# A change to a kernel

A Trainium2 kernel in Tile. Each change is traced through the code before it is run; then its result is given, and at the end why.

## The inputs

From the reference program:

~~~python
D_MODEL = 1024
BATCH = 1
SEQ = 256
DEPTH = 2
EPS = 1e-6
MLA_HEADS = 8
MLA_Q_LORA = 256
MLA_KV_LORA = 128
MLA_NOPE = 128
MLA_ROPE = 64
MLA_V = 128
MLA_QK = MLA_NOPE + MLA_ROPE
MLA_IN = MLA_Q_LORA + MLA_KV_LORA + MLA_ROPE
ROPE_THETA = 10000.0
Q_BLOCK = 128
MLSTM_HEADS = 8
MLSTM_V = D_MODEL // MLSTM_HEADS
MLSTM_QK = MLSTM_V // 2
MLSTM_QK_TOT = MLSTM_HEADS * MLSTM_QK
MLSTM_V_TOT = MLSTM_HEADS * MLSTM_V
MLSTM_IN = 2 * MLSTM_QK_TOT + MLSTM_V_TOT + D_MODEL + 2 * MLSTM_HEADS
MLSTM_CHUNK = 64
CONV_W = 4
GATE_CAP = 15.0
D_FF = 7 * D_MODEL // 2
N_EXPERTS = 8
TOP_K = 2
N_EVEN = (DEPTH + 1) // 2
N_ODD = DEPTH // 2
kernel_name = 'hybrid_mla_mlstm_moe_trunk'
~~~

The reference program's inputs, by name, type and shape:

~~~text
x: float32 [1, 256, 1024]
positions: int32 [1, 256]
norm_mix: float32 [2, 1024]
norm_ffn: float32 [2, 1024]
final_norm: float32 [1024]
mla_w_in: float32 [1, 1024, 448]
mla_q_norm: float32 [1, 256]
mla_w_qb: float32 [1, 256, 1536]
mla_kv_norm: float32 [1, 128]
mla_w_kvb: float32 [1, 128, 2048]
mla_w_out: float32 [1, 1024, 1024]
mlstm_w_in: float32 [1, 1024, 3088]
mlstm_conv_w: float32 [1, 4, 1024]
mlstm_conv_b: float32 [1, 1024]
mlstm_gate_b: float32 [1, 16]
mlstm_head_norm: float32 [1, 1024]
mlstm_w_out: float32 [1, 1024, 1024]
ffn_w_gate: float32 [1, 1024, 3584]
ffn_w_up: float32 [1, 1024, 3584]
ffn_w_down: float32 [1, 3584, 1024]
moe_router: float32 [1, 1024, 8]
moe_w_gate: float32 [1, 8, 1024, 3584]
moe_w_up: float32 [1, 8, 1024, 3584]
moe_w_down: float32 [1, 8, 3584, 1024]
~~~

## The kernel

This version passes the check below. Parts that the changes do not touch are left out, as marked.

~~~python
from contextlib import ExitStack
from functools import partial
import numpy as np
import concourse.bass as bass
import concourse.tile as tile
from concourse import mybir
from concourse.masks import make_identity
from concourse._compat import with_exitstack
F32 = mybir.dt.float32
F32R = mybir.dt.float32r
BF16 = mybir.dt.bfloat16
I32 = mybir.dt.int32
AF = mybir.ActivationFunctionType
OP = mybir.AluOpType
AX = mybir.AxisListType
P = 128
S = 256
NT = S // P
D = 1024
KB = D // P
EPS = 1e-6
HEADS = 8
Q_LORA, KV_LORA, NOPE, ROPE, VD = 256, 128, 128, 64, 128
QK = NOPE + ROPE
MLA_IN = Q_LORA + KV_LORA + ROPE
DFF = 3584
NCH = DFF // 512
NE = 8
MASKED = -1e30
SHIFT = 1000.0
TWO_PI = 6.283185307179586
NB_RAW = 9
NB_HI = 4
NB_LO = 4
AHEAD = 3
WARM1 = 8
WARM2 = 2
FIRST = 2
SECOND = 3
T_LAG = 2
START0 = 5
START1 = 1
START2 = 6
START3 = 2
START4 = 4
EARLY = (4, 0, 0), (4, 0, 1), (0, 0, 0), (0, 0, 1)
def _parts_of_two_pi():
    parts, rest = [], TWO_PI
    for bits in (8, 8, 8):
        m, e = np.frexp(rest)
        piece = float(np.ldexp(np.floor(m * 2**bits), e - bits))
        parts.append(piece)
        rest -= piece
    parts.append(float(np.float32(rest)))
    return parts
@with_exitstack
def trunk(ctx: ExitStack, tc: tile.TileContext, out, rope_inv, x, positions, norm_mix, norm_ffn,
          final_norm, mla_w_in, mla_q_norm, mla_w_qb, mla_kv_norm, mla_w_kvb, mla_w_out, mlstm_w_in,
          mlstm_conv_w, mlstm_conv_b, mlstm_gate_b, mlstm_head_norm, mlstm_w_out, ffn_w_gate,
          ffn_w_up, ffn_w_down, moe_router, moe_w_gate, moe_w_up, moe_w_down):
    nc = tc.nc
    one = ctx.enter_context(tc.tile_pool(name="one", bufs=1))
    weights = ctx.enter_context(tc.tile_pool(name="weights", bufs=1))
    big = ctx.enter_context(tc.tile_pool(name="big", bufs=1))
    work = ctx.enter_context(tc.tile_pool(name="work", bufs=2))
    psum = ctx.enter_context(tc.tile_pool(name="psum", bufs=1, space=bass.MemoryType.PSUM))
    count = [0]
    def uniq(name):
        count[0] += 1
        return f"{name}_{count[0]}"
    def const(shape, dtype, name):
        return one.tile(shape, dtype, name=name, tag=name)
    def bigt(shape, dtype, name):
        return big.tile(shape, dtype, name=uniq(name), tag="big", bufs=6)
    SHARED = {"lat": "hid", "qr": "act", "rope_u": "ye_hi", "rope_v": "ye_lo", "pr": "act", "pT": "hid",
              "conv": "hid", "qks": "act", "y": "hid",
              "pack0": "hT_hi", "pack1": "hT_lo", "pack2": "ye_hi", "pos_i": "oh", "pos_f": "oh", "ang": "ohT", "turns": "ohT",
              "rows": "hT_hi", "rb": "oh", "g_rows": "oh", "nM": "ye_hi", "gr": "ohT", "Mr": "ohT"}
    def tmp(shape, dtype, name):
        tag = SHARED.get(name, name)
        return work.tile(shape, dtype, name=uniq(name), tag=tag, bufs={"act": 3, "junk": 1}.get(tag, 2))
    def ps(tag, shape, dtype=F32):
        return psum.tile(shape, dtype, name=uniq("ps_" + tag), tag=tag, bufs=4)
    def load(src, shape, key=None):
        if key in early:
            return early.pop(key)
        n = int(np.prod(shape[1:]))
        t = weights.tile([P, 2048], F32, name=uniq("raw"), tag="raw", bufs=NB_RAW)
        v = t[:, :n]
        if len(shape) == 3:
            v = v.rearrange("p (k c) -> p k c", k=shape[1])
        nc.sync.dma_start(v, src)
        return v
    early = {}
    held = []
    def load_early(src, key):
        early[key] = bigt([P] + list(src.shape[1:]), F32, "early")
        nc.gpsimd.dma_start(early[key], src)
    class Stream:
        def __init__(self):
            self.items, self.ready, self.later, self.at = [], [], [], 0
        def piece(self, src, shape, use, after=None, key=None):
            raw = []
            def get(j):
                if not raw:
                    raw.append(load(src, shape, key))
                v = raw[0]
                return split(v[:, 2 * j:2 * j + 2] if shape[1] == 4 else v[:, j])
            self.items.append((lambda: get(0), lambda w: use(0, w), None))
            self.items.append((lambda: get(1), lambda w: use(1, w), after))
        def fill(self, upto):
            while len(self.ready) < upto and self.at + len(self.ready) < len(self.items):
                self.ready.append(self.items[self.at + len(self.ready)][0]())
        def soon(self, n, f):
            self.later.append([n, f])
        def run(self):
            while self.at < len(self.items):
                self.fill(AHEAD + 1)
                _, use, after = self.items[self.at]
                use(self.ready.pop(0))
                self.at += 1
                for entry in list(self.later):
                    entry[0] -= 1
                    if entry[0] == 0:
                        self.later.remove(entry)
                        entry[1]()
                if after:
                    after()
    def split(v, sub=nc.vector):
        shape = list(v.shape)
        n = int(np.prod(shape[1:]))
        hi = weights.tile([P, 1024], F32R, name=uniq("whi"), tag="whi", bufs=NB_HI)[:, :n]
        lo = weights.tile([P, 1024], F32R, name=uniq("wlo"), tag="wlo", bufs=NB_LO)[:, :n]
        if len(shape) == 3:
            hi = hi.rearrange("p (k c) -> p k c", k=shape[1])
            lo = lo.rearrange("p (k c) -> p k c", k=shape[1])
        with ExitStack() as order:
            if held:
                for ins in held.pop(0):
                    order.enter_context(tc.issue_after(ins))
            nc.scalar.copy(hi, v)
            if sub:
                sub.tensor_sub(lo, v, hi.bitcast(F32))
        return hi, lo
    def mm3(o, l, r, start, stop):
        nc.tensor.matmul(o, l[0], r[0], start=start, stop=False)
        nc.tensor.matmul(o, l[0], r[1], start=False, stop=False)
        nc.tensor.matmul(o, l[1], r[0], start=False, stop=stop)
    def cols(w):
        return w.rearrange("(k p) c -> p k c", p=P)
# ... lines 151 to 156 left out
    PACKS = [("pack0", [(norm_mix[0:1].rearrange("l (b p) -> (l b) p", p=P), 8)]),
             ("pack1", [(mla_q_norm.rearrange("l (b p) -> (l b) p", p=P), 2), (mla_kv_norm, 1)]),
             ("pack2", [(norm_ffn.rearrange("l (b p) -> (l b) p", p=P), 16),
                        (norm_mix[1:2].rearrange("l (b p) -> (l b) p", p=P), 8),
                        (mlstm_conv_w.rearrange("o w (b p) -> (o w b) p", p=P), 32),
                        (mlstm_conv_b.rearrange("o (b p) -> (o b) p", p=P), 8),
                        (mlstm_head_norm.rearrange("o (b p) -> (o b) p", p=P), 8)])]
    NCOL = 83
    COL_MIX0, COL_Q, COL_KV, COL_FFN, COL_MIX1, COL_CW, COL_CB, COL_HN = 0, 8, 10, 11, 27, 35, 67, 75
    packs = []
    def load_pack(i, queue):
        name, parts = PACKS[i]
        n = sum(rows for _, rows in parts)
        pack = tmp([n, P], F32, name)
        at_row = 0
        for src, rows in parts:
            queue.dma_start(pack[at_row:at_row + rows], src)
            at_row += rows
        packs.append((pack, n))
    load_pack(0, nc.scalar)
    pos_i = tmp([NT, P], I32, "pos_i")
    nc.gpsimd.dma_start(pos_i, positions.rearrange("o (b p) -> (o b) p", p=P))
    inv = const([P, ROPE // 2], F32, "inv")
    nc.scalar.dma_start(inv, rope_inv.to_broadcast([P, ROPE // 2]))
# ... lines 181 to 188 left out
    nc.sync.dma_start(raw_g, cols(mlstm_w_in[0])[:, :, 3072:3088])
    wr = const([P, KB, NE], F32, "wr")
    nc.sync.dma_start(wr, cols(moe_router[0]))
    filler = const([P, 512], BF16, "filler")
    nc.vector.memset(filler, 1.0)
    def keep_warm(n):
        p = ps("b", [P, 512])
        for _ in range(n):
            nc.tensor.matmul(p, filler[:, :P], filler, start=True, stop=True)
# ... lines 198 to 219 left out
    slots = const([P, S], F32, "slots")
    nc.gpsimd.iota(slots, pattern=[[1, S]], base=-int(SHIFT), channel_multiplier=0,
                   allow_small_or_imprecise_dtypes=True)
    earlier = const([P, NE, NE], F32, "earlier")
    nc.gpsimd.memset(earlier, 1.0)
    nc.gpsimd.affine_select(out=earlier, in_=earlier, compare_op=OP.is_gt, fill=0.0, base=0,
                            pattern=[[1, NE], [-1, NE]], channel_multiplier=0)
    R = 32 + HEADS
    gg = const([P, NT, R], F32, "gg")
# ... lines 229 to 234 left out
    def to_columns(i, c0):
        pack, n = packs[i]
        p = ps("b", [P, n])
        nc.tensor.transpose(p, pack, ident[:n, :n])
        nc.vector.tensor_copy(col[:, c0:c0 + n], p)
    def gain(i):
        return col[:, i:i + 1]
    def rsqrt_steps(ssq, scales, name):
        n = ssq.shape[1]
        v = tmp([P, n], F32, name + "_v")
        y = tmp([P, n], F32, name + "_y")
# ... lines 246 to 252 left out
        if n <= NT:
            steps.append(partial(nc.vector.tensor_scalar, v, v, -0.5, None, op0=OP.mult))
        for _ in range(3):
            if n <= NT:
# ... lines 257 to 265 left out
    def rsqrt(ssq, scales, name):
        y, steps = rsqrt_steps(ssq, scales, name)
        for step in steps:
            step()
        return y
    def square_sum(src, acc):
        junk = tmp([P, 1024], BF16, "junk")[:, :int(np.prod(src.shape[1:]))]
        nc.scalar.activation(junk, src, AF.Square, accum_out=acc)
    class Turned:
        def __init__(self, gain0):
            self.gain0, self.p = gain0, {}
        def turn(self, b, h):
            for k in range(4 * h, 4 * h + 4):
                if b == 0 and k % 2 == 0:
                    self.p[k // 2] = ps("a", [P, 2, S])
                nc.tensor.transpose(self.p[k // 2][:, k % 2, b * P:(b + 1) * P], xs[:, b, k * P:(k + 1) * P], ident)
        def parts(self, h):
            if h == 0:
                self.pair = bigt([P, KB, S], F32R, "xT_hi"), bigt([P, KB, S], F32R, "xT_lo")
            for k in (4 * h, 4 * h + 2, 4 * h + 1, 4 * h + 3):
                last = gain_split(self.pair[0][:, k:k + 1], self.pair[1][:, k:k + 1], self.p[k // 2][:, k % 2:k % 2 + 1],
                           self.gain0 + k)
            held[:] = [[(), last], [(), held[-1] if held else (), last, last]][h]
        def done(self, b, h):
            if h == 1:
                for bb in range(NT):
                    self.turn(bb, b)
                self.parts(b)
            if (b, h) == (1, 1):
                self.ssq = tmp([P, NT], F32, "turned_s")
                for bb in range(NT):
                    square_sum(xs[:, bb], self.ssq[:, bb:bb + 1])
        def rsqrt(self, name):
            return rsqrt(self.ssq, [(0, NT, D)], name)
    def gain_split(hi, lo, t, i):
        n = t.shape[1]
        for j in range(n):
            first = nc.scalar.activation(hi[:, j], t[:, j], AF.Copy, scale=gain(i + j))
            second = nc.vector.scalar_tensor_tensor(lo[:, j], t[:, j], gain(i + j), hi[:, j].bitcast(F32),
                                                    op0=OP.mult, op1=OP.subtract)
        return first.ins, second.ins
    def tok(pair, k, b):
        return pair[0][:, k, b * P:(b + 1) * P], pair[1][:, k, b * P:(b + 1) * P]
    def at(pair, *idx):
        return pair[0][idx], pair[1][idx]
    def add_to_x(p, b, h):
        nc.vector.tensor_add(xs[:, b, h * 512:(h + 1) * 512], p, xs[:, b, h * 512:(h + 1) * 512])
    def in_order():
        return tc.manual_schedule(engines={nc.tensor.engine, nc.vector.engine, nc.scalar.engine})
    class Out:
        def __init__(self, w, done=None):
            self.w, self.done = w, done
            self.acc = {(b, h): ps("b", [P, 512]) for b in range(NT) for h in range(2)}
        def rows(self, i, pair, then=None):
            raw = load(cols(self.w)[:, 2 * i:2 * i + 2], [P, 2, D])
            wps = [split(raw[:, kk]) for kk in range(2)]
# ... lines 322 to 334 left out
    def rope_steps(dst, src, cb, sb, n, on=nc.vector):
        H = ROPE // 2
        cb = cb[:, None, :].to_broadcast([P, n, H])
        sb = sb[:, None, :].to_broadcast([P, n, H])
        steps = []
        for half, cu, cv, op in ((slice(0, H), cb, sb, on.tensor_sub), (slice(H, ROPE), sb, cb, on.tensor_add)):
            u = tmp([P, HEADS, H], F32, "rope_u")[:, :n]
            v = tmp([P, HEADS, H], F32, "rope_v")[:, :n]
            steps += [partial(on.tensor_mul, u, src[:, :, :H], cu),
                      partial(on.tensor_mul, v, src[:, :, H:], cv),
                      partial(op, dst[:, :, half], u, v)]
        return steps
    def rope(*args):
        for f in rope_steps(*args):
            f()
    first = ExitStack()
    first.enter_context(in_order())
    to_columns(0, 0)
    pos_f = tmp([NT, P], F32, "pos_f")
    nc.vector.tensor_copy(pos_f, pos_i)
    posp = ps("b", [P, NT])
    pos = const([P, NT], F32, "pos")
    ssq = tmp([P, NT], F32, "mix0_s")
    x_p = [ps("a", [P, 2, S]) for _ in range(KB // 2)]
    for b in range(NT):
# ... lines 360 to 362 left out
        if b == 0:
            nc.tensor.transpose(posp, pos_f, ident[:NT, :NT])
            nc.vector.tensor_copy(pos, posp)
        keep_warm((START1, START2)[b])
    ang = tmp([P, NT, ROPE // 2], F32, "ang")
    turns = tmp([P, NT, ROPE // 2], F32, "turns")
    magic = 1.5 * 2.0**23
    sin = const([P, NT, ROPE // 2], F32, "sin")
    cos = const([P, NT, ROPE // 2], F32, "cos")
    steps = [partial(nc.vector.tensor_scalar, ang[:, b], inv, pos[:, b:b + 1], None, op0=OP.mult) for b in range(NT)]
    steps += [partial(nc.vector.tensor_scalar, turns, ang, 1.0 / TWO_PI, magic, op0=OP.mult, op1=OP.add),
             partial(nc.vector.tensor_scalar, turns, turns, magic, None, op0=OP.subtract)]
    for part in _parts_of_two_pi():
        steps.append(partial(nc.vector.scalar_tensor_tensor, ang, turns, -part, ang, op0=OP.mult, op1=OP.add))
    steps += [partial(nc.vector.tensor_scalar, ang, ang, TWO_PI / 2, -TWO_PI / 2, op0=OP.min, op1=OP.max),
              partial(nc.vector.scalar_tensor_tensor, turns, ang, -1.0, ang, op0=OP.mult, op1=OP.max)]
    rx, more = rsqrt_steps(ssq, [(0, NT, D)], "mix0")
    steps += more
    def step(n=1):
        for _ in range(min(n, len(steps))):
            steps.pop(0)()
    aT = bigt([P, KB, S], F32R, "xT_hi"), bigt([P, KB, S], F32R, "xT_lo")
    def x_block(k):
        gain_split(aT[0][:, k:k + 1], aT[1][:, k:k + 1], x_p[k // 2][:, k % 2:k % 2 + 1], COL_MIX0 + k)
        step(2)
# ... lines 388 to 390 left out
    def in_split(i, sub=nc.vector):
        w = split(raw_in[i // 2][:, 2 * (i % 2):2 * (i % 2) + 2], sub)
        step(2)
        return w
    def in_products(i, w, b):
        for l, r in ((0, 0), (1, 0), (0, 1)):
            for kk in range(2):
                k = 2 * i + kk
                nc.tensor.matmul(proj[b][:, :MLA_IN], aT[l][:, k, b * P:(b + 1) * P], w[r][:, kk],
                                 start=k + l + r == 0, stop=k == KB - 1 and r == 1)
    def q_split(k, half, sub=nc.vector):
        return split(raw_qb[k][:, half * 4 * QK:(half + 1) * 4 * QK], sub)
    QSUB = nc.gpsimd, nc.gpsimd
    w_in = [in_split(0)]
    x_block(4)
    w_in.append(in_split(1))
    for k in (6, 5, 7):
        x_block(k)
    for i in range(2, 4):
        w_in.append(in_split(i, nc.gpsimd if i == 3 else nc.vector))
    for b in range(NT):
        in_products(0, w_in[0], b)
    to_columns(1, 8)
    wq_first = [q_split(0, 0, QSUB[0])]
    step(len(steps))
    nc.scalar.activation(sin, ang, AF.Sin)
    nc.scalar.activation(cos, turns, AF.Sin, scale=-1.0, bias=half_pi)
    for b in range(NT):
        in_products(1, w_in[1], b)
    wq_first.append(q_split(1, 0, QSUB[1]))
    for b in range(NT):
        in_products(2, w_in[2], b)
# ... lines 423 to 426 left out
    def lat_squares(b):
        square_sum(proj[b][:, :Q_LORA], ssq[:, b:b + 1])
        square_sum(proj[b][:, Q_LORA:Q_LORA + KV_LORA], ssq[:, NT + b:NT + b + 1])
    lat_p = [ps("a", [P, 2, S]) for _ in range(2)]
    lats = []
    for b in range(NT):
        in_products(3, w_in[3], b)
        lat = tmp([P, 512], F32, "lat")
        lats.append(lat)
        (nc.vector.tensor_copy, nc.scalar.copy)[b](lat[:, :MLA_IN], proj[b][:, :MLA_IN])
        if b == 0:
            lat_squares(b)
    for b in range(NT):
        lat = lats[b]
        nc.vector.tensor_copy(lat[:, 448:], proj[b][:, 384:448])
        for k in range(3):
            nc.tensor.transpose(lat_p[k % 2][:, k // 2, b * P:(b + 1) * P], lat[:, k * P:(k + 1) * P], ident)
        keep_warm((START3, START4)[b])
    by_two = [P, 2, NT]
    ssq2 = ssq.rearrange("p (a b) -> p a b", b=NT)
    r, more = rsqrt_steps(ssq, [(0, NT, Q_LORA), (NT, 2 * NT, KV_LORA)], "lat")
    r2 = r.rearrange("p (a b) -> p a b", b=NT)
    steps += [partial(nc.vector.tensor_mul, ssq2, ssq2, rx2[:, None, :].to_broadcast(by_two))] + more
# ... lines 450 to 458 left out
    def lat_block(k):
        gain_split(cT_hi[:, k:k + 1], cT_lo[:, k:k + 1], lat_p[k % 2][:, k // 2:k // 2 + 1], COL_Q + k)
# ... lines 461 to 467 left out
    def q_rotary(wq4, b):
        p = ps("a", [P, 4, ROPE])
        for k in range(2):
            mm3(p, tok(cT, k, b), at(wq4[k], slice(None), slice(None), slice(NOPE, QK)), k == 0, k == 1)
        return p
    def by_head(wq):
        return [tuple(w.rearrange("p (h c) -> p h c", h=4) for w in wk) for wk in wq]
    qr_first = [q_rotary(by_head(wq_first), b) for b in range(NT)]
    rows = tmp([P, 2, S], F32, "rows")
    rows_p = ps("b", [P, 2, S])
    for a in range(2):
        for b in range(NT):
            nc.tensor.matmul(rows_p[:, a, b * P:(b + 1) * P], r[:, 2 * a + b:2 * a + b + 1].to_broadcast([P, P]), ident,
                             start=True, stop=True)
    nc.scalar.activation(rows[:, 0], rows_p[:, 0], AF.Copy, scale=scale)
    nc.scalar.copy(rows[:, 1], rows_p[:, 1])
    first.close()
    to_columns(2, 11)
    rq = rows[:, 0][:, None, :].to_broadcast([P, 2, S])
    rkv = rows[:, 1][:, None, :].to_broadcast([P, 2, S])
    rot = bigt([P, HEADS // 2 + 2, S], F32, "rot")
    qrT, krT = rot[:, :HEADS // 2], rot[:, HEADS // 2:]
    nc.gpsimd.memset(krT, 0.0)
    def rotary_key():
        kr_p = ps("b", [P, S])
        for b in range(NT):
            kr = tmp([P, 2, ROPE], F32, "kr")
            cx = tmp([P, 2, ROPE // 2], F32, "cx")
            for i, table in enumerate((cos, sin)):
                nc.vector.tensor_scalar(cx[:, i], table[:, b], rx[:, b:b + 1], None, op0=OP.mult)
            rope(kr, lats[b][:, 384:].rearrange("p (n c) -> p n c", n=2), cx[:, 0], cx[:, 1], 2)
            nc.tensor.transpose(kr_p[:, b * P:(b + 1) * P], kr, ident)
        nc.scalar.copy(krT[:ROPE, 0], kr_p[:ROPE])
        nc.scalar.copy(krT[ROPE:, 1], kr_p[ROPE:])
    vt = bigt([P, NT, D], F32, "vt")
    probs, outs = [], []
    def attend(h, pr, q, k):
        s = ps("b", [P, 3, P])
        sf = s.rearrange("p a c -> p (a c)")
# ... lines 507 to 514 left out
        for b in range(NT):
            blk = slice(b, 2 * b + 1)
            nc.vector.tensor_reduce(nm[:, b:b + 1], s[:, blk], axis=AX.XY, op=OP.max, negate=True)
            nc.scalar.activation(pr[:, blk], s[:, blk], AF.Exp, bias=nm[:, b:b + 1], accum_out=sm[:, b:b + 1])
        nc.vector.reciprocal(sm, sm)
        for b in range(NT):
            blk = slice(b, 2 * b + 1)
            nc.vector.tensor_scalar(pr[:, blk], pr[:, blk], sm[:, b:b + 1], None, op0=OP.mult)
    def heads_out(h2):
        o = ps("a", [P, 2, S])
        for j in range(2):
            h = 2 * h2 + j
            t = ps("a", [P, 3, P])
            for i in range(3):
                nc.tensor.transpose(t[:, i], probs[h][:, i], ident)
            pT = tmp([P, 3, P], F32, "pT")
            nc.vector.tensor_copy(pT, t)
            nc.tensor.matmul(o[:, j], vt[:, 0, h * VD:(h + 1) * VD], pT[:, 0:2], start=True, stop=False)
            nc.tensor.matmul(o[:, j, P:], vt[:, 1, h * VD:(h + 1) * VD], pT[:, 2], start=False, stop=True)
        hi = tmp([P, 2, S], F32R, "hT_hi")
        lo = tmp([P, 2, S], F32R, "hT_lo")
        nc.scalar.copy(hi, o)
        nc.vector.tensor_sub(lo, o, hi.bitcast(F32))
        return hi, lo
    for half in range(2):
# ... lines 540 to 545 left out
        for b in range(NT):
            p = q_rotary(wq4, b) if half else qr_first[b]
            qr = tmp([P, 4, ROPE], F32, "qr")
            rope(qr, p, cq[:, b, 0], cq[:, b, 1], 4)
            qrs.append(qr)
        for h in range(hs, hs + 4, 2):
            p = ps("a", [P, 2, S])
# ... lines 553 to 570 left out
        for b in range(NT):
# ... lines 572 to 574 left out
            nc.scalar.copy(qrT[:, 2 * half:2 * half + 2, b * P:(b + 1) * P], t)
        pr4 = bigt([P, 4, 3, P], F32, "pr")
        for h in range(hs, hs + 4):
            if half and h % 2 == 0:
                outs.append(heads_out(h // 2 - 2))
            probs.append(pr4[:, h - hs])
            attend(h, probs[h], qT[:, h - hs], kT[:, h - hs])
    x_ffn = Turned(COL_FFN)
    out_mla = Out(mla_w_out[0], x_ffn.done)
    for h2 in range(HEADS // 2):
        if h2 >= 2:
            outs.append(heads_out(h2))
        if h2:
            out_mla.rows(h2 - 1, outs[h2 - 1])
    with in_order():
        out_mla.rows(HEADS // 2 - 1, outs[-1])
    class Chunk:
        def __init__(self, aT, r, nb, wg, wu, wd, c, down, before):
            self.nb, self.wd, self.c, self.down = nb, wd, c, down
            self.hid = []
            act = []
            for which, w in enumerate((wg, wu)):
                p = [ps("a", [P, 512]) for _ in range(nb)]
                for i in range(2):
                    raw = load(cols(w)[:, 4 * i:4 * i + 4, c * 512:(c + 1) * 512], [P, 4, 512])
                    for k2 in range(2):
                        wp = split(raw[:, 2 * k2:2 * k2 + 2])
                        for b in range(nb):
                            for kk in range(2):
                                k = 4 * i + 2 * k2 + kk
                                mm3(p[b], tok(aT, k, b), at(wp, slice(None), kk), k == 0, k == KB - 1)
                for b in range(nb):
                    if which == 0:
                        a = tmp([P, 512], F32, "act")
                        nc.scalar.activation(a, p[b], AF.Silu, scale=r[:, b:b + 1])
                        act.append(a)
                    else:
                        hid = tmp([P, 512], F32, "hid")
                        nc.vector.scalar_tensor_tensor(hid, p[b], r[:, b:b + 1], act[b], op0=OP.mult, op1=OP.mult)
                        self.hid.append(hid)
                if which == 0 and before:
                    before.transposed()
        def transposed(self, tags=("hT_hi", "hT_lo")):
            self.parts = parts = []
            for b in range(self.nb):
                t = ps("a", [P, 4, P])
                for j in range(4):
                    nc.tensor.transpose(t[:, j], self.hid[b][:, j * P:(j + 1) * P], ident)
                hi = tmp([P, 4, P], F32R, tags[0])
                lo = tmp([P, 4, P], F32R, tags[1])
                nc.scalar.copy(hi, t)
                nc.vector.tensor_sub(lo, t, hi.bitcast(F32))
                parts.append((hi, lo))
        def finish(self, i):
            k = 4 * self.c + 2 * i
            raw = load(cols(self.wd)[:, k:k + 2], [P, 2, D])
            self.down(self.c, i, self.parts, [split(raw[:, kk]) for kk in range(2)])
    aT = x_ffn.pair
    r = x_ffn.rsqrt("ffn0")
    acc_ffn = {}
    x_mix = Turned(COL_MIX1)
    def dense_down(c, i, parts, wps):
        final = c == NCH - 1 and i == 1
        order = [(kk, h, b) for kk in range(2) for h in range(2) for b in range(NT)]
        if final:
            order.sort(key=lambda o: o[1:])
        for kk, h, b in order:
            first = c == 0 and i + kk == 0
            if first:
                acc_ffn[b, h] = ps("b", [P, 512])
            mm3(acc_ffn[b, h], at(parts[b], slice(None), 2 * i + kk),
                at(wps[kk], slice(None), slice(h * 512, h * 512 + 512)), first, final and kk == 1)
            if final and kk == 1:
                add_to_x(acc_ffn[b, h], b, h)
                x_mix.done(b, h)
    last = None
    for c in range(NCH):
        ch = Chunk(aT, r, NT, ffn_w_gate[0], ffn_w_up[0], ffn_w_down[0], c, dense_down, last)
        if last:
            last.finish(0)
            if c == NCH - 1:
                ch.transposed(("ye_hi", "ye_lo"))
            last.finish(1)
        last = ch
    last.finish(0)
    with in_order():
        last.finish(1)
    aT = x_mix.pair
    w1 = mlstm_w_in[0]
    wg = weights.tile([P, KB, 2, 2 * HEADS], F32R, name=uniq("whi"), tag="whi", bufs=NB_HI)
    nc.scalar.copy(wg[:, :, 0], raw_g)
    nc.vector.tensor_sub(wg[:, :, 1], raw_g, wg[:, :, 0].bitcast(F32))
    qk = bigt([P, KB, S], F32, "qk")
    def by_channel(piece):
        p2 = [ps("a", [P, 2, S]) for _ in range(2)]
        for i in range(2):
            raw = load(cols(w1)[:, 4 * i:4 * i + 4, piece * 512:(piece + 1) * 512], [P, 4, 512])
            for k2 in range(2):
                wp = split(raw[:, 2 * k2:2 * k2 + 2])
                for j in range(4):
                    for kk in range(2):
                        k = 4 * i + 2 * k2 + kk
                        mm3(p2[j // 2][:, j % 2], at(wp, slice(None), kk, slice(j * P, (j + 1) * P)),
                            at(aT, slice(None), k), k == 0 and j % 2 == 0, k == KB - 1 and j % 2 == 1)
        return p2
    def convolved(c, p):
        src = tmp([P, S], F32, "qks")
        nc.vector.tensor_mul(src, p, rb)
        cv = tmp([P, S], F32, "conv")
        nc.scalar.activation(cv, src, AF.Identity, scale=gain(COL_CW + 3 * 8 + c), bias=gain(COL_CB + c))
        on = nc.vector
        for d in range(1, 4):
            on.scalar_tensor_tensor(cv[:, d:], src[:, :S - d], gain(COL_CW + (3 - d) * 8 + c), cv[:, d:],
                                    op0=OP.mult, op1=OP.add)
        nc.scalar.activation(qk[:, c], cv, AF.Silu)
    pq = by_channel(0)
    rx = x_mix.rsqrt("mix1")
    rb_p = ps("b", [P, S])
    for b in range(NT):
        nc.tensor.matmul(rb_p[:, b * P:(b + 1) * P], rx[:, b:b + 1].to_broadcast([P, P]), ident, start=True, stop=True)
    rb = tmp([P, S], F32, "rb")
    nc.scalar.copy(rb, rb_p)
    G = 2 * HEADS
    rows_p = ps("b", [2 * G, S])
    for k in range(KB):
        for n in range(2):
            nc.tensor.matmul(rows_p, wg[:, k].rearrange("p a c -> p (a c)"), aT[n][:, k],
                             start=k + n == 0, stop=k == KB - 1 and n == 1)
    g_rows = tmp([2 * G, S], F32, "g_rows")
    nc.vector.tensor_copy(g_rows, rows_p)
    gl = const([P, NT, G], F32, "gl")
    gates_p = ps("b", [P, NT, 2, G])
    for b in range(NT):
        nc.tensor.transpose(gates_p[:, b].rearrange("p a c -> p (a c)"), g_rows[:, b * P:(b + 1) * P], ident[:2 * G, :2 * G])
    nc.vector.tensor_copy(gl, gates_p[:, :, 0])
    nc.vector.tensor_add(gl, gl, gates_p[:, :, 1])
    for b in range(NT):
        nc.vector.scalar_tensor_tensor(gl[:, b], gl[:, b], rx[:, b:b + 1], gate_b, op0=OP.mult, op1=OP.add)
    nc.scalar.activation(gl, gl, AF.Tanh, scale=1.0 / 15.0)
    nc.vector.tensor_scalar(gl, gl, 15.0, None, op0=OP.mult)
    lf = const([P, NT, HEADS], F32, "lf")
    nc.scalar.activation(lf, gl[:, :, HEADS:], AF.Exp, scale=-1.0)
    nc.scalar.activation(lf, lf, AF.Ln, bias=1.0)
    Fp = ps("b", [P, NT, HEADS])
    nc.tensor.matmul(Fp[:, 0], upto, lf[:, 0], start=True, stop=True)
    nc.tensor.matmul(Fp[:, 1], ones, lf[:, 0], start=True, stop=False)
    nc.tensor.matmul(Fp[:, 1], upto, lf[:, 1], start=False, stop=True)
# ... lines 722 to 726 left out
    for b in range(NT):
        nc.tensor.transpose(gp[:, b * P:(b + 1) * P], gg[:, b], ident)
    gr = tmp([R, S], F32, "gr")
    nc.vector.tensor_copy(gr, gp)
    Mr = tmp([R, S], F32, "Mr")
    nc.vector.tensor_tensor_scan(Mr, gr, gr, 0.0, op0=OP.max, op1=OP.max)
    nM = tmp([R, 3, P], F32R, "nM")
    for blocks, src in ((slice(0, 2), Mr), (slice(2, 3), Mr[:, P:])):
        n = src.shape[1] // P
        src = src.rearrange("p (a c) -> p a c", a=n)
        nc.vector.tensor_scalar(nM[:, blocks], src, -1.0, None, op0=OP.mult)
        nc.vector.scalar_tensor_tensor(nM[32:, blocks], src[32:], -1.0, nM[32:, blocks].bitcast(F32),
                                       op0=OP.mult, op1=OP.subtract)
    Mp = ps("b", [P, NT, HEADS])
    for b in range(NT):
        nc.tensor.transpose(Mp[:, b], Mr[:HEADS, b * P:(b + 1) * P], ident[:HEADS, :HEADS])
    floor = const([P, NT, HEADS], F32, "floor")
    nc.vector.tensor_sub(floor, nF, Mp)
# ... lines 745 to 747 left out
    def by_token(c0):
        pv = [ps("a", [P, 512]) for _ in range(NT)]
        for i in range(2):
            raw = load(cols(w1)[:, 4 * i:4 * i + 4, c0:c0 + 512], [P, 4, 512])
            for k2 in range(2):
                wp = split(raw[:, 2 * k2:2 * k2 + 2])
                for b in range(NT):
                    for kk in range(2):
                        k = 4 * i + 2 * k2 + kk
                        mm3(pv[b], tok(aT, k, b), at(wp, slice(None), kk), k == 0, k == KB - 1)
        return pv
    vx = bigt([P, NT, HEADS, VD + 1], F32, "vx")
    nc.gpsimd.memset(vx[:, :, :, VD:], 1.0)
    for piece in range(2):
        pv = by_token(1024 + piece * 512)
        if piece == 0:
            for c in range(4):
                convolved(4 + c, pq[c // 2][:, c % 2])
        else:
            nc.scalar.activation(floor, floor, AF.Exp)
        for b in range(NT):
            nc.scalar.activation(vx[:, b, 4 * piece:4 * piece + 4, :VD], pv[b].rearrange("p (h c) -> p h c", h=4),
                                 AF.Copy, scale=rx[:, b:b + 1])
    wts = [bigt([P, 4, 3, P], F32, "wts") for _ in range(2)]
    for h in range(HEADS):
        e = ps("b", [P, 3, P])
        ef = e.rearrange("p a c -> p (a c)")
        nc.tensor.matmul(ef, identb, masks.rearrange("p a c -> p (a c)"), start=True, stop=False)
        nc.tensor.matmul(ef, pick[:, h:h + 1].to_broadcast([R, P]), nM.rearrange("p a c -> p (a c)"),
                         start=False, stop=True)
        ex = tmp([P, 3, P], F32, "pr")
        nc.scalar.activation(ex[:, 0:2], e[:, 0:2], AF.Exp, bias=gg[:, 0, h:h + 1])
        nc.scalar.activation(ex[:, 2], e[:, 2], AF.Exp, bias=gg[:, 1, h:h + 1])
        s = ps("b", [P, 3, P])
        part = slice((h % 2) * 64, (h % 2) * 64 + 64)
        qh, kh = qk[part, h // 2], qk[part, 4 + h // 2]
        nc.tensor.matmul(s[:, 0:2], kh[:, :P], qh, start=True, stop=True)
        nc.tensor.matmul(s[:, 2], kh[:, P:], qh[:, P:], start=True, stop=True)
        nc.vector.scalar_tensor_tensor(wts[h // 4][:, h % 4], s, 0.125, ex, op0=OP.mult, op1=OP.mult)
    hm = []
    den = tmp([P, NT * HEADS], F32, "den")
    hsq = tmp([P, NT * HEADS], F32, "hsq")
    for h in range(HEADS):
        wt = wts[h // 4][:, h % 4]
        n = ps("b", [P, NT, VD + 1])
        nc.tensor.matmul(n[:, 0], wt[:, 0], vx[:, 0, h], start=True, stop=True)
        nc.tensor.matmul(n[:, 1], wt[:, 1], vx[:, 0, h], start=True, stop=False)
        nc.tensor.matmul(n[:, 1], wt[:, 2], vx[:, 1, h], start=False, stop=True)
        dh = den[:, 2 * h:2 * h + 2]
        nc.vector.scalar_tensor_tensor(dh, n[:, :, VD], -1.0, floor[:, :, h], op0=OP.mult, op1=OP.max)
        nc.vector.tensor_tensor(dh, n[:, :, VD], dh, op=OP.max)
        for b in range(NT):
            square_sum(n[:, b, :VD], hsq[:, 2 * h + b:2 * h + b + 1])
        hm.append(wt[:, 0:2])
        nc.vector.tensor_copy(hm[h], n[:, :, :VD])
    nc.vector.reciprocal(den, den)
    nc.vector.tensor_mul(hsq, hsq, den)
    nc.vector.tensor_mul(hsq, hsq, den)
    r = rsqrt(hsq, [(0, NT * HEADS, VD)], "head")
    nc.vector.tensor_mul(r, r, den)
    og = bigt([P, NT, D], F32, "og")
    for piece in range(2):
        pv = by_token(2048 + piece * 512)
        for b in range(NT):
            nc.scalar.activation(og[:, b, piece * 512:(piece + 1) * 512], pv[b], AF.Sigmoid, scale=rx[:, b:b + 1])
    for e, c, i in EARLY[:3]:
        load_early(cols(moe_w_down[0, e])[:, 4 * c + 2 * i:4 * c + 2 * i + 2], (e, c, i))
    xT = {}
    x_gain = bigt([P, NT, D], F32, "x_gain")
    ssq_h = const([P, 2, NT], F32, "ssq_h")
    lg = const([P, NT, NE], F32, "lg")
    lg_p = []
    gt = const([P, NT, NE, NE], F32, "gt")
    eq = const([P, NT, NE, NE], F32, "eq")
    rank = const([P, NT, NE], F32, "rank")
    sel = const([P, NT, NE], BF16, "sel")
    slot = const([P, NT, NE], F32, "slot")
    gains = []
    for h in range(2):
        gains.append(tmp([P, 512], F32, ("ye_hi", "ye_lo")[h]))
        nc.gpsimd.dma_start(gains[h], norm_ffn[1:2, h * 512:(h + 1) * 512].to_broadcast([P, 512]))
    def times_gain(b, h):
        part = slice(h * 512, (h + 1) * 512)
        nc.vector.tensor_mul(x_gain[:, b, part], xs[:, b, part], gains[h])
    def square(b, h):
        square_sum(xs[:, b, h * 512:(h + 1) * 512], ssq_h[:, h, b:b + 1])
    def transposed(b, h):
        t = ps("a", [P, 4, P])
        for j in range(4):
            nc.tensor.transpose(t[:, j], xs[:, b, (4 * h + j) * P:(4 * h + j + 1) * P], ident)
        xT[b, h] = tmp([P, 4, P], F32, "hid" if b and h else "act")
        nc.scalar.copy(xT[b, h], t)
    def logits(b, h):
        if not h:
            lg_p.append(ps("a", [P, NE]))
        for j in range(4):
            k = 4 * h + j
            nc.tensor.matmul(lg_p[b], xT[b, h][:, j], wr[:, k], start=k == 0, stop=k == KB - 1)
    def compare(b):
        full = [P, NE, NE]
        other = lg[:, b][:, None, :].to_broadcast(full)
        mine = lg[:, b][:, :, None].to_broadcast(full)
        nc.vector.tensor_copy(lg[:, b], lg_p[b])
        nc.vector.tensor_tensor(gt[:, b], other, mine, op=OP.is_gt)
        nc.vector.tensor_tensor(eq[:, b], other, mine, op=OP.is_equal)
        nc.vector.tensor_mul(eq[:, b], eq[:, b], earlier)
    def to_router(b, h):
        if h == 0:
            square(b, h)
            times_gain(b, h)
        elif b == 0:
            transposed(0, 0)
            transposed(1, 0)
            square(0, 1)
        else:
            transposed(0, 1)
            logits(0, 0)
            transposed(1, 1)
            logits(1, 0)
            logits(0, 1)
            times_gain(0, 1)
            times_gain(1, 1)
            square(1, 1)
            logits(1, 1)
    nc.vector.tensor_mul(wr, wr, col[:, COL_FFN + KB:COL_FFN + 2 * KB][:, :, None].to_broadcast([P, KB, NE]))
    out_mlstm = Out(mlstm_w_out[0], to_router)
    before = None
    for h2 in range(HEADS // 2):
        t = ps("a", [P, 2, S])
        y = tmp([P, 2, NT, VD], F32, "y")
        for j in range(2):
            h = 2 * h2 + j
            for b in range(NT):
                nc.vector.scalar_tensor_tensor(y[:, j, b], hm[h][:, b], r[:, 2 * h + b:2 * h + b + 1],
                                               og[:, b, h * VD:(h + 1) * VD], op0=OP.mult, op1=OP.mult)
                nc.tensor.transpose(t[:, j, b * P:(b + 1) * P], y[:, j, b], ident)
        hi = tmp([P, 2, S], F32R, "hT_hi")
        lo = tmp([P, 2, S], F32R, "hT_lo")
        gain_split(hi, lo, t, COL_HN + 2 * h2)
        if before:
            out_mlstm.rows(h2 - 1, before)
        before = hi, lo
    tokens, act, hid, hT, acc, frow = {}, {}, {}, {}, {}, []
    def expert_chunk(e, c):
        chunk = slice(c * 512, (c + 1) * 512)
        for w, after in ((moe_w_gate, gated), (moe_w_up, upped)):
            p = []
            for i in range(2):
                moe.piece(cols(w[0, e])[:, 4 * i:4 * i + 4, chunk], [P, 4, 512], partial(inner, e, i, p),
                          partial(after, e, c, p) if i else None)
    def inner(e, i, p, j, w):
        if i + j == 0:
            p.append(ps("a", [P, 512]))
        xg = tokens[e][0]
        for kk in range(2):
            k = 4 * i + 2 * j + kk
            mm3(p[0], (xg[:, 0, k], xg[:, 1, k]), at(w, slice(None), kk), k == 0, k == KB - 1)
    def gated(e, c, p):
        act[e, c] = tmp([P, 512], F32, "act")
        nc.scalar.activation(act[e, c], p[0], AF.Silu, scale=tokens[e][2])
        if c == 3 and e + 1 < NE:
            oh = one_hot(e + 1, 0)
            pair = bigt([P, 2, KB, P], F32R, "xg")
            for k4 in range(2):
                moe.soon(2 + 2 * k4, partial(gather, oh, pair, k4))
            moe.soon(6, lambda: tokens.update({e + 1: (pair, by_slot(oh, F32R), scales(oh))}))
        elif c == 3:
            frow.append(bigt([P, D], F32, "frow"))
            nc.gpsimd.dma_start(frow[0], final_norm[None, :].to_broadcast([P, D]))
    def upped(e, c, p):
        h = tmp([P, 512], F32, "hid")
        nc.vector.scalar_tensor_tensor(h, p[0], tokens[e][2], act.pop((e, c)), op0=OP.mult, op1=OP.mult)
        def transposed():
            t = ps("a", [P, 4, P])
            for j in range(4):
                nc.tensor.transpose(t[:, j], h[:, j * P:(j + 1) * P], ident)
            hi = tmp([P, 4, P], F32R, "hT_hi")
            lo = tmp([P, 4, P], F32R, "hT_lo")
            nc.scalar.copy(hi, t)
            nc.vector.tensor_sub(lo, t, hi.bitcast(F32))
            hT[e, c] = hi, lo
        moe.soon(T_LAG, transposed)
    def expert_down(e, c):
        for i in range(2):
            moe.piece(cols(moe_w_down[0, e])[:, 4 * c + 2 * i:4 * c + 2 * i + 2], [P, 2, D], partial(outer, e, c, i),
                      partial(summed, e) if i and c == NCH - 1 else None, (e, c, i))
    def outer(e, c, i, j, w):
        k = 2 * i + j
        for h in range(2):
            if c + k == 0:
                acc[h] = ps("b", [P, 512])
            mm3(acc[h], at(hT[e, c], slice(None), k), at(w, slice(None), slice(h * 512, h * 512 + 512)),
                c + k == 0, c == NCH - 1 and k == 3)
    def summed(e):
        ye = []
        for h in range(2):
            hi = tmp([P, 512], F32R, "ye_hi")
            nc.scalar.copy(hi, acc[h])
            ye.append([hi])
        for h in range(2):
            lo = tmp([P, 512], F32R, "ye_lo")
            nc.vector.tensor_sub(lo, acc[h], ye[h][0].bitcast(F32))
            ye[h].append(lo)
        for h in range(2):
            for b in range(NT):
                if e + 1 < NE:
                    moe.soon(1 + h, partial(scatter, e, h, b, ye[h]))
                else:
                    scatter(e, b, h, ye[b])
    def scatter(e, h, b, ye):
        ohT = tokens[e][1]
        p = ps("b", [P, 512])
        for n, part in enumerate(ye):
            nc.tensor.matmul(p, ohT[:, b * P:(b + 1) * P], part, start=n == 0, stop=n == 1)
        xo = xs[:, b, h * 512:(h + 1) * 512]
        nc.vector.scalar_tensor_tensor(xo, p, cw[:, b, e:e + 1], xo, op0=OP.mult, op1=OP.add)
    moe = Stream()
    for e in range(NE):
        for c in range(NCH):
            expert_chunk(e, c)
            if e + c:
                expert_down(*((e, c - 1) if c else (e - 1, NCH - 1)))
    expert_down(NE - 1, NCH - 1)
    for e, c, i in EARLY[3:]:
        load_early(cols(moe_w_down[0, e])[:, 4 * c + 2 * i:4 * c + 2 * i + 2], (e, c, i))
    region = ExitStack()
    region.enter_context(in_order())
    out_mlstm.rows(HEADS // 2 - 1, before, partial(moe.fill, FIRST))
    keep_warm(WARM1)
    for b in range(NT):
        compare(b)
    nc.vector.tensor_add(gt, gt, eq)
    nc.vector.tensor_reduce(rank, gt, axis=AX.X, op=OP.add)
    nc.vector.tensor_scalar(sel, rank, 2.0, None, op0=OP.is_lt)
    pp = ps("a", [P, 3, NE])
    nc.tensor.matmul(pp[:, 0], beforeb, sel[:, 0], start=True, stop=True)
    nc.tensor.matmul(pp[:, 1], onesb, sel[:, 0], start=True, stop=False)
# ... lines 985 to 988 left out
    nc.vector.scalar_tensor_tensor(slot, sel, -SHIFT, pp[:, 0:2], op0=OP.mult, op1=OP.add)
    is1 = const([P, NT, NE], F32, "is1")
    is2 = const([P, NT, NE], F32, "is2")
    top = const([P, 2, NT], F32, "top")
    tt = const([P, NT, NE], F32, "tt")
    cw = const([P, NT, NE], F32, "cw")
    most = const([P, 1], F32, "most")
    over = const([1, 1], I32, "over")
    def two_best():
        nc.vector.tensor_scalar(is2, rank, 1.0, None, op0=OP.is_equal)
        nc.vector.tensor_reduce(top[:, 0], lg, axis=AX.X, op=OP.max)
        nc.vector.tensor_mul(tt, lg, is2)
        nc.vector.tensor_reduce(most, pp[:, 2], axis=AX.X, op=OP.max)
        nc.vector.tensor_reduce(top[:, 1], tt, axis=AX.X, op=OP.add)
    def their_weights():
        nc.vector.tensor_sub(top[:, 1], top[:, 1], top[:, 0])
        nc.vector.tensor_scalar(is1, rank, 0.0, None, op0=OP.is_equal)
        nc.vector.tensor_scalar(over, most[0:1], float(P), None, op0=OP.is_gt)
        nc.vector.tensor_mul(top[:, 1], top[:, 1], r)
        nc.scalar.activation(top[:, 0], top[:, 1], AF.Sigmoid, scale=-1.0)
        nc.scalar.activation(top[:, 1], top[:, 1], AF.Sigmoid)
    def combine_weights():
        for b in range(NT):
            nc.vector.tensor_scalar(cw[:, b], is1[:, b], top[:, 0, b:b + 1], None, op0=OP.mult)
        for b in range(NT):
            nc.vector.scalar_tensor_tensor(cw[:, b], is2[:, b], top[:, 1, b:b + 1], cw[:, b], op0=OP.mult, op1=OP.add)
    def one_hot(e, base):
        oh = tmp([P, NT, P], F32, "oh")
        for b in range(NT):
            nc.vector.tensor_scalar(oh[:, b], slots[:, base:base + P], slot[:, b, e:e + 1], None, op0=OP.is_equal)
        return oh
    def by_slot(oh, dtype):
        ohT = tmp([P, S], dtype, "ohT")
        t = ps("a", [P, S])
        for b in range(NT):
            nc.tensor.transpose(t[:, b * P:(b + 1) * P], oh[:, b], ident)
        nc.scalar.copy(ohT, t)
        return ohT
    def scales(oh):
        p = ps("a", [P, 1])
        for b in range(NT):
            nc.tensor.matmul(p, oh[:, b], r[:, b:b + 1], start=b == 0, stop=b == NT - 1)
        scale = tmp([P, 1], F32, "scale")
        nc.vector.tensor_copy(scale, p)
        return scale
    def gathered(oh, k4):
        t = ps("a", [P, 4, P])
        for b in range(NT):
            for j in range(4):
                k = 4 * k4 + j
                nc.tensor.matmul(t[:, j], x_gain[:, b, k * P:(k + 1) * P], oh[:, b],
                                 start=b + j == 0, stop=b == NT - 1 and j == 3)
        return t
    def gather(oh, pair, k4):
        t = gathered(oh, k4)
        hi, lo = pair[:, 0, 4 * k4:4 * k4 + 4], pair[:, 1, 4 * k4:4 * k4 + 4]
        nc.scalar.copy(hi, t)
        nc.vector.tensor_sub(lo, t, hi.bitcast(F32))
    oh = one_hot(0, 0)
    ssq = tmp([P, NT], F32, "moe_s")
    nc.vector.tensor_add(ssq, ssq_h[:, 0], ssq_h[:, 1])
# ... lines 1050 to 1052 left out
    for k4 in range(2):
        gather(oh, pair, k4)
    tokens[0] = pair, by_slot(oh, F32R), scales(oh)
    moe.soon(1, two_best)
    moe.soon(2, their_weights)
# ... lines 1058 to 1062 left out
    with tc.If(rv > 0):
        for e in range(NE):
            oh = one_hot(e, P)
            ohT, scale = by_slot(oh, F32), scales(oh)
            for k4 in range(2):
                nc.vector.tensor_copy(xg[:, 4 * k4:4 * k4 + 4], gathered(oh, k4))
            acc = [ps("b", [P, 512]) for _ in range(2)]
            for c in range(NCH):
                gu = []
                for w in (moe_w_gate[0, e], moe_w_up[0, e]):
                    p = ps("a", [P, 512])
                    for i in range(2):
                        raw = load(cols(w)[:, 4 * i:4 * i + 4, c * 512:(c + 1) * 512], [P, 4, 512])
                        for kk in range(4):
                            nc.tensor.matmul(p, xg[:, 4 * i + kk], raw[:, kk], start=i + kk == 0, stop=i + kk == 4)
                    gu.append(p)
                a = tmp([P, 512], F32, "act")
                nc.scalar.activation(a, gu[0], AF.Silu, scale=scale)
                hid = tmp([P, 512], F32, "hid")
                nc.vector.scalar_tensor_tensor(hid, gu[1], scale, a, op0=OP.mult, op1=OP.mult)
                t = ps("a", [P, 4, P])
                for j in range(4):
                    nc.tensor.transpose(t[:, j], hid[:, j * P:(j + 1) * P], ident)
                hT = tmp([P, 4, P], F32, "hT_hi")
                nc.vector.tensor_copy(hT, t)
                for i in range(2):
# ... lines 1089 to 1094 left out
            for h in range(2):
                ye = tmp([P, 512], F32, "ye_hi")
                nc.scalar.copy(ye, acc[h])
                for b in range(NT):
                    p = ps("a", [P, 512])
                    nc.tensor.matmul(p, ohT[:, b * P:(b + 1) * P], ye, start=True, stop=True)
                    xo = xs[:, b, h * 512:(h + 1) * 512]
                    nc.vector.scalar_tensor_tensor(xo, p, cw[:, b, e:e + 1], xo, op0=OP.mult, op1=OP.add)
# ... lines 1103 to 1117 left out
_INS = ["x", "positions", "norm_mix", "norm_ffn", "final_norm", "mla_w_in", "mla_q_norm", "mla_w_qb",
# ... lines 1119 to 1121 left out
def kernel(**inputs):
# ... lines 1123 to 1128 left out
    args = {"rope_inv": nc.dram_tensor("rope_inv_dram", inv.shape, F32, kind="ExternalInput").ap()}
    for name in _INS:
        a = np.ascontiguousarray(inputs[name])
        arrays[f"{name}_dram"] = a
        args[name] = nc.dram_tensor(f"{name}_dram", a.shape, mybir.dt.from_np(a.dtype), kind="ExternalInput").ap()
    args["out"] = nc.dram_tensor("out_dram", (1, S, D), F32, kind="ExternalOutput").ap()
    with tile.TileContext(nc) as tc:
        trunk(tc, **args)
    r = run(nc, [arrays], core_ids=[0])
    return r.results[0]["out_dram"]
~~~

## The check

Each version is built for the chip and then run in the instruction-level simulator with its race detector on. The run must end, and the outputs must be finite and agree with the reference within bounds. A version can fail by a data race, a semaphore race, a deadlock, NaN or inf, wrong values, a read of memory that it has not written, or a refusal by the build. The simulator fills memory that was never written with NaN and refuses most reads of bytes that still belong to an earlier tile. Tile gives a tile its slot at its first write; tiles of one tag take their slots in the order in which the code first writes them, while other ready work may be reordered; a deadlock over slots is found when the kernel is built.

## Change 1, to the kernel above

~~~diff
--- before.py
+++ after.py
@@ -29,7 +29,8 @@
 MASKED = -1e30
 SHIFT = 1000.0
 TWO_PI = 6.283185307179586
-NB_RAW = 9
+JUNK = "hT_lo"
+NB_RAW = 10
 NB_HI = 4
 NB_LO = 4
 AHEAD = 3
@@ -43,7 +44,7 @@
 START2 = 6
 START3 = 2
 START4 = 4
-EARLY = (4, 0, 0), (4, 0, 1), (0, 0, 0), (0, 0, 1)
+EARLY = (4, 0, 0), (4, 0, 1), (0, 1, 1), (6, 0, 0)
 def _parts_of_two_pi():
     parts, rest = [], TWO_PI
     for bits in (8, 8, 8):
@@ -72,13 +73,13 @@
         return one.tile(shape, dtype, name=name, tag=name)
     def bigt(shape, dtype, name):
         return big.tile(shape, dtype, name=uniq(name), tag="big", bufs=6)
-    SHARED = {"lat": "hid", "qr": "act", "rope_u": "ye_hi", "rope_v": "ye_lo", "pr": "act", "pT": "hid",
+    SHARED = {"lat": "hid", "qr": "act", "rope_u": "hT_hi", "rope_v": "hT_lo", "pr": "act", "pT": "hid",
               "conv": "hid", "qks": "act", "y": "hid",
-              "pack0": "hT_hi", "pack1": "hT_lo", "pack2": "ye_hi", "pos_i": "oh", "pos_f": "oh", "ang": "ohT", "turns": "ohT",
-              "rows": "hT_hi", "rb": "oh", "g_rows": "oh", "nM": "ye_hi", "gr": "ohT", "Mr": "ohT"}
+              "pack0": "hT_hi", "pack1": "hT_lo", "pack2": "hT_hi", "pos_i": "oh", "pos_f": "oh", "ang": "ohT", "turns": "ohT",
+              "junk": JUNK, "ye_hi": "hT_hi", "ye_lo": "hT_lo", "gt": "oh", "eq": "ohT", "rows": "hT_hi", "rb": "oh", "g_rows": "oh", "nM": "hT_hi", "gr": "ohT", "Mr": "ohT"}
     def tmp(shape, dtype, name):
         tag = SHARED.get(name, name)
-        return work.tile(shape, dtype, name=uniq(name), tag=tag, bufs={"act": 3, "junk": 1}.get(tag, 2))
+        return work.tile(shape, dtype, name=uniq(name), tag=tag, bufs={"act": 3, "hT_hi": 3, "hT_lo": 3}.get(tag, 2))
     def ps(tag, shape, dtype=F32):
         return psum.tile(shape, dtype, name=uniq("ps_" + tag), tag=tag, bufs=4)
     def load(src, shape, key=None):
@@ -653,7 +654,7 @@
         if last:
             last.finish(0)
             if c == NCH - 1:
-                ch.transposed(("ye_hi", "ye_lo"))
+                ch.transposed(("hT_hi", "hT_lo"))
             last.finish(1)
         last = ch
     last.finish(0)
@@ -817,14 +818,14 @@
     ssq_h = const([P, 2, NT], F32, "ssq_h")
     lg = const([P, NT, NE], F32, "lg")
     lg_p = []
-    gt = const([P, NT, NE, NE], F32, "gt")
-    eq = const([P, NT, NE, NE], F32, "eq")
+    gt = tmp([P, NT, NE, NE], F32, "gt")
+    eq = tmp([P, NT, NE, NE], F32, "eq")
     rank = const([P, NT, NE], F32, "rank")
     sel = const([P, NT, NE], BF16, "sel")
     slot = const([P, NT, NE], F32, "slot")
     gains = []
     for h in range(2):
-        gains.append(tmp([P, 512], F32, ("ye_hi", "ye_lo")[h]))
+        gains.append(tmp([P, 512], F32, ("hT_hi", "hT_lo")[h]))
         nc.gpsimd.dma_start(gains[h], norm_ffn[1:2, h * 512:(h + 1) * 512].to_broadcast([P, 512]))
     def times_gain(b, h):
         part = slice(h * 512, (h + 1) * 512)
~~~

### Trace

1. Hunks in order.
 - `JUNK = "hT_lo"` is new, and `NB_RAW` goes from 9 to 10 (tag `raw`, 8192 B per slot).
 - `EARLY` keeps `(4, 0, 0), (4, 0, 1)`, and its last two keys become `(0, 1, 1), (6, 0, 0)`. They are held in `big` slots.
 - `SHARED`: `rope_u`, `pack2`, `nM`, `ye_hi` go to `hT_hi`. `rope_v`, `ye_lo`, `junk` go to `hT_lo`. `gt` goes to `oh` and `eq` to `ohT`.
 - `tmp`: `hT_hi` and `hT_lo` get 3 bufs, and the single junk slot goes.
 - `ch.transposed(("hT_hi", "hT_lo"))` is used for the last dense chunk.
 - `gt`, `eq` become `tmp` tiles, and `gains` is named `hT_hi`/`hT_lo`.

2. Space. Removed: `ye_hi` 2 x 2048, `ye_lo` 2 x 2048, `junk` 2048, `gt` and `eq` 512 each, together 11264 B. Added: one `hT_hi`, one `hT_lo` (4096) and one `raw` (8192), 12288 B. The net is +1024 B.
 Large pools: `big` 6 x 8256 = 49536, `raw` 81920, `whi`/`wlo` 32768, and `act`, `hid`, `hT`, `oh`, `ohT` 6144 + 4096 + 12288 + 2048 + 2048 = 26624. The sum is 190848 against about 212992 usable (the Trainium skill's SBUF page gives roughly 208 KiB after the DMA scratch).
 `xs` adds 8192 and the printed constants several KiB more. Several constants are left out, so the total cannot be closed; nothing printed exceeds the limit, but the margin may be a few KiB.

3. Sizes in shared tags. Junk is `[P, 1024]` BF16 = 2048 B, equal to a `hT_lo` tile `[P, 2, S]` F32R. `gt` is 2*8*8*4 = 512 B inside an `oh` slot of 1024 B. `nM` is 1536 B and `rope_u` 1024 B inside 2048. Every operand stays in SBUF with its old dtype, so no engine rule changes.

4. Front part. `pack0` and `pack2` take two `hT_hi` slots, and `rows` takes the third. Does `rows`, written inside `first`, wait on `pack2`, released only by `to_columns(2, 11)` after `first.close()`? There are three slots and `pack0` was released at `to_columns(0, 0)`, so `rows` has a slot. In `hT_lo`, `pack1` holds one until `to_columns(1, 8)`; junk tiles have only scalar writes and cycle through the other two.

5. Attention. `rows` stays live through both halves (the uses lie in left-out lines). `rope_u` has two further slots and each half of `rope_steps` ends with `op` reading `u, v`, so tiles retire in sequence. In half 1 the ropes precede `heads_out(0)` and `heads_out(1)`. Those two plus `rows` make three. For h2 = 2, `out_mla.rows(0, outs[0])` was already traced, freeing a slot for the third pair; h2 = 3 follows `rows(1, ...)`. The place of the `rotary_key()` call is left out; its ropes are self-contained.
 At `x_ffn.done(1, 1)` the junk needs one `hT_lo` slot beside the last `lo`, and the earlier `lo` tiles have been read by then.

6. Dense chunks. For a middle c, `before.transposed()` makes two hi and two lo of chunk c-1, and chunk c-2 was finished in the previous trip. That is 2 of 3.
 At c = 6: chunk 5 holds two, `last.finish(0)` reads half, then `ch.transposed(("hT_hi", "hT_lo"))` wants two more before `last.finish(1)` is traced. Chunk 6's b = 0 takes the third slot; b = 1 must wait for chunk 5's b = 0, whose last reader is in `last.finish(1)`, later in the code. Is that a cycle?
 This piece lies outside `with in_order():`, which opens only for the final `last.finish(1)`. The later `finish(1)` needs `raw`, `whi`, `wlo`, `acc_ffn` and chunk 5's parts. None of them depends on chunk 6's b = 1 tile: its `t` occupies one of four `a` banks, and `finish(1)` allocates no `a`. Ready work may overtake the blocked `nc.scalar.copy(hi, t)`. So `finish(1)` runs, both old pairs are released, and b = 1 is written. It costs time but is not a cycle.

7. `x_mix.done` in the ordered region. `final` sorts by `(h, b)`, so `(1, 1)` is last and `square_sum` follows all matmuls on chunk 6's parts. Two parts plus one free slot serve the junk; the second junk follows the first on ScalarE. No later instruction is needed for the slot.

8. mLSTM. `nM` is the only `hT_hi` holder until the `e` matmuls. Head junks (16) cycle in `hT_lo`. Then `gains[0]`, `gains[1]` pin one slot each. Pairs: hi0, hi1 fill the tag; hi2 needs `rows(0, ...)`, traced at h2 = 1; hi3 needs `rows(1, ...)`, traced at h2 = 2. Both come earlier in the code.
 In the region, `square(0, 0)` needs an `hT_lo` slot: `gains[1]`, lo3, and lo2's. lo2 was read by `rows(2, before)` ahead of the region, so its slot is released. The remaining three squares cycle there, in scalar order. `times_gain(1, 1)` frees `gains[1]` and depends on no blocked instruction.

9. `gt`/`eq`. Their first write is in `compare(0)`. Previous `oh` holders are `rb` and `g_rows`; `rb`'s last reader is `convolved`, long before. `ohT` holders `gr`, `Mr` end before `floor`. Both b parts are written before `nc.vector.tensor_add(gt, gt, eq)`, and the last read is the `rank` reduce. `one_hot(0, 0)` and `by_slot` come after; `two_best` reads `rank`, not `gt`. Nothing stale is read.

10. `EARLY` in `big`. The order is early(4,0,0), (4,0,1), (0,1,1), then early(6,0,0), `x_gain`, pair 0: exactly six. The fourth early load precedes the region, and its slot comes from tiles whose readers precede it.
 Pair 1 is first written by `gather` two items after `gated(0, 3)`. The stream order is chunk 0, chunk 1, down 0, chunk 2, down 1, chunk 3, so `(0, 1, 1)` was split in down 1 and its slot is free.
 From then to expert 4: two of expert 4, (6,0,0), `x_gain`, pair e, pair e+1 = six. Pair 2 takes pair 0's slot, whose `inner` reads ended with chunk (0, 6). After down (4, 0), two are free; after down (6, 0), three. `frow` at e = 7 fits. Keys match `(e, c, i)` and the shapes match `[P, 2, D]`.

11. Expert boundary in `hT_hi`. `transposed` of (e+1, 0) fires two items into down (e, 6). Live are hT[e,6] and hT[e+1,0]. `summed(e)` runs after the last `outer`: ye_hi 0 takes the third slot, ye_hi 1 takes hT[e,6]'s, whose matmul readers stand earlier in tensor order. `hT_lo` mirrors this. Scatters fire at 1 and 2 items, all inside chunk (e+1, 1), before its own `transposed`. Nothing in an ordered stream waits on a later instruction. For e = 7 the scatters run at once. Inside `tc.If`, one `hT` and one `ye` suffice.

12. Weighing. Values are untouched: the same data go through renamed slots. The riskiest places are chunk 6's second transposed tile, closed by `with in_order():` starting only after that loop, and the `big` count of six, closed by `(0, 1, 1)` being used before `gated(0, 3)`. The remaining doubt is the unformed space total and left-out rope calls. The forecast is that the version passes.

Verdict before the run: it passes the check (chance of passing: 77 in 100).

### Result

The version passed the check.

## Why change 1 passed

A near version deadlocked:

~~~text
DeadlockException: Deadlock detected!
Tile junk_61_374 (needed by I-375, InstActivation from kernel.py::274) is waiting for a slot of tag 'hid' of pool 'work' (bufs=2); all of that tag's slots are held by lat_51_334, lat_54_346.
Tile ps_a_84_469 (needed by I-470, InstMatmult from kernel.py::147) is waiting for a slot of tag 'a' of pool 'psum' (bufs=4); all of that tag's slots are held by ps_a_49_326, ps_a_65_403, ps_a_66_410, ps_a_83_455.
[cut]
~~~

From that version to this one:

~~~diff
--- before.py
+++ after.py
@@ -30,6 +30,6 @@
 SHIFT = 1000.0
 TWO_PI = 6.283185307179586
-JUNK = "hid"
-NB_RAW = 9
+JUNK = "hT_lo"
+NB_RAW = 10
 NB_HI = 4
 NB_LO = 4
~~~

The easiest place to break is the `lat` section inside `first`, where `in_order()` fixes ScalarE's sequence. Both `lat` tiles share tag `hid` and stay live until `rotary_key` reads `lats[b][:, 384:]`, after `first.close()`.

With `JUNK = "hid"`, `junk_61_374` had to wait for a `hid` slot while `lat_51_334` and `lat_54_346` held both. That activation is likely the second `lat_squares` call, whose line is left out. It fills `ssq`, which the later steps need, and later ScalarE work in the region, the first write of `rows` among it, stands behind it; the ropes in `rotary_key` that would release `lat` first write `rope_u` tiles, which share tag `hT_hi` with `rows` and come after it in the code, so these readers never come. The waiting `ps_a_84_469` is likely a consequence.

`JUNK = "hT_lo"` with `"hT_lo": 3` prevents this. At that point the printed holder `pack1` has already been read by `to_columns(1, 8)`, and junk tiles have no later reader. The original kernel was protected by a separate one-slot `junk` tag. The other differing line, `NB_RAW`, concerns tag `raw`, which the printed part of the message does not name.

The rule, from the code and the message: a tile first written in a fixed order must not need a slot whose release depends on later work that stands behind that write.

The trace in hindsight. The forecast was right. Step 4 decided it for the near fault: `pack1` leaves `hT_lo` at `to_columns(1, 8)` and the junk tiles cycle. It did not mention that the `lat` tiles pin both `hid` slots, and step 12 ranked other places as riskiest.

The sums of 11264, 12288 and 190848 bytes recount, as do the six `big` tiles and the 16 head junks. Step 6 rested on ready work overtaking the blocked copy outside `in_order()`; the build's success agrees. Steps 2 and 5 rested on left-out lines: the result settles that the space suffices and that the rope calls find slots in the build and simulator. A chip run is not run.

To carry over. When a scratch tile moves into a shared tag, list that tag's live holders at each first write inside a manually ordered region, and check that every needed release comes from work that does not depend on the scratch write.
